# A change to a kernel

A Trainium2 kernel in Tile. Each change is traced through the code before it is run; then its result is given, and at the end why.

## The inputs

From the reference program:

~~~python
D_MODEL = 1024
BATCH = 1
SEQ = 1024
DEPTH = 2
DEC_BATCH = 1
DEC_SEQ = 32
PAST_LEN = 512
CHUNK = 64
N_EVEN = (DEPTH + 1) // 2
N_ODD = DEPTH // 2
PLE_DIM = 256
D_FF = -(-8 * D_MODEL // (3 * 256)) * 256
DEEPNORM_ALPHA = (2 * DEPTH) ** 0.25
DEEPNORM_BETA = (8 * DEPTH) ** -0.25
POOL_WIDTH = D_MODEL // 2
POOL_WINDOWS = (2, 4, 8, 16)
POOL_GROUP = POOL_WIDTH // len(POOL_WINDOWS)
POOL_HIST = max(POOL_WINDOWS) - 1
CONV_WIDTH = D_MODEL // 2
CONV_K = 3
EVEN_PROJ = POOL_WIDTH + 3 * CONV_WIDTH
SGU_WIDTH = D_MODEL // 2
SGU_BLOCK = 128
SGU_GROUPS = 4
SGU_GDIM = SGU_WIDTH // SGU_GROUPS
SSM_INNER = D_MODEL // 2
SSM_HEADDIM = 64
SSM_HEADS = SSM_INNER // SSM_HEADDIM
SSM_GROUPS = 2
SSM_STATE = 128
SSM_CONV_K = 4
SSM_XBC = SSM_INNER + 2 * SSM_GROUPS * SSM_STATE
ODD_PROJ = 2 * SGU_WIDTH + SSM_INNER + SSM_XBC + SSM_HEADS
MIX_WIDTH = D_MODEL
kernel_name = 'hybrid_pool_conv_sgu_ssd_stream_step'
_first_inputs = setup_inputs
~~~

The reference program's inputs, by name, type and shape:

~~~text
x_prompt: float32 [1, 1024, 1024]
x_sample: float32 [1, 32, 1024]
p_prompt: float32 [2, 1, 1024, 256]
p_sample: float32 [2, 1, 32, 256]
state_pool: float32 [1, 1, 15, 512]
state_conv: float32 [1, 1, 2, 512]
state_ssm_conv: float32 [1, 1, 3, 1024]
state_ssm: float32 [1, 1, 8, 64, 128]
w_in_even: float32 [1, 1024, 2048]
pool_mix_w: float32 [1, 4, 128, 128]
pool_scale: float32 [1, 512]
conv_w: float32 [1, 3, 512]
w_out_even: float32 [1, 1024, 1024]
w_in_odd: float32 [1, 1024, 2568]
sgu_w: float32 [1, 4, 128, 128]
sgu_b: float32 [1, 4, 128]
sgu_ln_g: float32 [1, 512]
sgu_ln_b: float32 [1, 512]
ssm_conv_w: float32 [1, 4, 1024]
ssm_conv_b: float32 [1, 1024]
ssm_dt_bias: float32 [1, 8]
ssm_a_log: float32 [1, 8]
ssm_d: float32 [1, 8]
ssm_norm_w: float32 [1, 512]
w_out_odd: float32 [1, 1024, 1024]
ln1_g: float32 [2, 1024]
ln1_b: float32 [2, 1024]
ln2_g: float32 [2, 1024]
ln2_b: float32 [2, 1024]
w_ff1: float32 [2, 1024, 2816]
w_ff3: float32 [2, 1024, 2816]
w_ff2: float32 [2, 2816, 1024]
w_ple: float32 [2, 256, 1024]
w_ple_gate: float32 [2, 1024, 1024]
~~~

## The kernel

This version passes the check below. Parts that the changes do not touch are left out, as marked.

~~~python
from contextlib import ExitStack
import numpy as np
import concourse.bass as bass
from concourse import mybir
F32 = mybir.dt.float32
F32R = mybir.dt.float32r
AF = mybir.ActivationFunctionType
ALU = mybir.AluOpType
PSUM = bass.MemoryType.PSUM
DRAM = bass.MemoryType.DRAM
P = 128
SEQ, DEC = 1024, 32
T = SEQ + DEC
D = 1024
KD = D // P
DFF = 2816
NF = DFF // P
NG = NF // 2
ALPHA = 4.0**0.25
EPS = 1e-5
CH = [(0, 384), (384, 384), (768, 288)]
TH = T // 2
WINDOWS = (2, 4, 8, 16)
DV = 520
UNIT = 2 * DV
LN_A, LN_B, LN_C, LN_D, LN_S = 4.0, 5.0, 2.0, 4.0, 1.0
SSD_US, SGU_US = 6.0, 6.0
WARM = 4
def tok_loc(tt):
    if tt < 6:
        return tt // 3, (tt % 3) * P, P
    if tt < 8:
        return 2, (tt - 6) * P, P
    return 2, 256, DEC
def col(ap, n):
    return ap.unsqueeze(2).to_broadcast([ap.shape[0], ap.shape[1], n])
class Weights:
    AHEAD = 4
    def __init__(self, nc, pool, order):
        self.nc, self.pool, self.count, self.rest = nc, pool, 0, None
        self.made, self.items, self.temps = [], self._make(order), None
    def place(self):
        self.count += 1
        self.rest = None
        return self.pool.tile([P, 2, T], F32R, tag="w", name=f"w{self.count}", bufs=4)
    def half(self):
        if self.rest is None:
            t = self.place()
            self.rest = t[:, :, TH:TH + 512]
            return t[:, :, 0:512]
        t, self.rest = self.rest, None
        return t
    def raw(self, src):
        self.count += 1
        raw = self.pool.tile([P, T], F32, tag="raw", name=f"raw{self.count}", bufs=2)[:, :src.shape[1]]
        self.nc.sync.dma_start(out=raw, in_=src)
        return raw
    def temp(self, n):
        self.count += 1
        return self.temps.tile([P, TH], F32, tag="bf", name=f"bf{self.count}", bufs=5)[:, :n]
    def split(self, t, x):
        hi, lo = t[:, 0, :], t[:, 1, :]
        self.nc.scalar.activation(hi, x, AF.Copy)
        self.nc.vector.tensor_tensor(lo, x, hi.bitcast(F32), op=ALU.subtract)
        return hi, lo
    def sub(self, a, b, op=ALU.subtract):
        t = self.temp(a.shape[1])
        self.nc.vector.tensor_tensor(t, a, b, op=op)
        return t
    def _make(self, order):
        for kind, key, src in order:
            if kind == "steps":
                yield from src()
            elif kind == "unit":
                raw = self.raw(src)
                yield key, 2, self.split(self.place()[:, :, :src.shape[1]], raw)
            elif kind == "22":
                yield key, 1, self.split(self.half(), self.raw(src[1][:, 512:1024]))
            else:
                r0, r1 = (self.raw(v) for v in src)
                a11, a12, a21, a22 = (r[:, h * 512:(h + 1) * 512] for r in (r0, r1) for h in range(2))
                own = lambda x: (key, 1, self.split(self.half(), x))
                if kind != "sums":
                    yield own(a11)
                if kind == "own":
                    yield own(a12)
                s1 = self.sub(a21, a22, ALU.add)
                s2 = self.sub(s1, a11)
                if kind != "own":
                    yield own(s2)
                    yield own(self.sub(a11, a21))
                    yield own(s1)
                if kind == "all":
                    yield own(a12)
                if kind != "sums":
                    yield own(self.sub(a12, s2))
                if kind == "all":
                    yield own(a22)
    def prefetch(self, n=AHEAD):
        while sum(m[1] for m in self.made) < n:
            item = next(self.items, None)
            if item is None:
                return
            self.made.append(item)
    def get(self, *keys):
        while len(self.made) < len(keys):
            self.made.append(next(self.items))
        out = []
        for key in keys:
            k, _, value = self.made.pop(0)
            assert k == key, (k, key)
            out.append(value)
        self.prefetch()
        return out
def plan(a, steps, ple):
    order = []
    def add(name, *ids):
        for i in ids:
            order.append(("unit", (name, i), a[name][i]))
    for layer in range(2):
        if layer == 0:
            add("w_in0", *range(16))
        else:
            for name, n in (("w_xbc", 8), ("w_dv", 4), ("w_u", 4), ("w_z", 4)):
                add(name, *range(n))
        add(f"w_out{layer}", *range(8))
        for f in range(2):
            add(f"w1_{layer}", f)
            add(f"w3_{layer}", f)
        def blocks(kind, g):
            for w in (1, 3):
                order.append((kind, (layer, w, g), [a[f"w{w}_{layer}"][2 * g + i] for i in range(2)]))
        for kind in ("own", "sums", "22"):
            blocks(kind, 1)
        for g in range(2, NG):
            blocks("all", g)
        order.append(("steps", None, lambda layer=layer: steps(layer)))
        order.append(("steps", None, lambda layer=layer: ple(layer)))
# ... lines 139 to 143 left out
    def __init__(self, kernel):
        super().__init__([None] * len(CH))
        self.kernel, self.pieces = kernel, [0] * len(CH)
    def __getitem__(self, c):
        while self.pieces[c] < KD // 2:
            self.kernel.step()
        return super().__getitem__(c)
class Kernel:
    def __init__(self, nc, tc, a):
        self.nc, self.tc, self.a = nc, tc, a
        self.pe_us, self.deferred = 0.0, []
    def defer(self, us, fn):
        self.deferred.append((self.pe_us + us, fn))
    def step(self):
        self.deferred.sort(key=lambda d: d[0])
        self.deferred.pop(0)[1]()
    def flush(self):
        while self.deferred:
            self.step()
    def passed(self, columns):
        self.pe_us += columns / 2400
        while self.deferred and min(d[0] for d in self.deferred) <= self.pe_us:
            self.step()
    def mm3(self, ps, w, sel, x, k, lo, n, first, last):
        nc = self.nc
        wh, wl = w[0][sel], w[1][sel]
        xh, xl = x[0][:, k, lo:lo + n], x[1][:, k, lo:lo + n]
        nc.tensor.matmul(ps, wh, xh, start=first, stop=False)
        nc.tensor.matmul(ps, wl, xh, start=False, stop=False)
        nc.tensor.matmul(ps, wh, xl, start=False, stop=last)
    def bank(self, tag="mm"):
        self.nbank = getattr(self, "nbank", 0) + 1
        return self.psum.tile([P, 512], F32, tag=tag, name=f"{tag}{self.nbank}", bufs=self.psum_bufs[tag])
    def feature_mm(self, w, x, c, kk=KD, sel=None, k0=0):
        n = CH[c][1]
        ps = self.bank()
        for k in range(kk):
            self.mm3(ps[:, :n], w, sel(k), x[c], k0 + k, 0, n, k == 0, k == kk - 1)
        self.passed(3 * kk * n)
        return ps
    @staticmethod
    def in_sel(k):
        return (slice(None), slice(k * P, (k + 1) * P))
    def build(self):
        nc, tc, a = self.nc, self.tc, self.a
        with ExitStack() as ctx:
            const = ctx.enter_context(tc.tile_pool(name="const", bufs=1))
            dram = ctx.enter_context(tc.tile_pool(name="dram", bufs=1, space=DRAM))
            ring = ctx.enter_context(tc.tile_pool(name="ring", bufs=1, side="right"))
# ... lines 193 to 195 left out
            self.stream = const.tile([P, KD, T], F32, name="stream")
# ... lines 197 to 204 left out
            cst = const.tile([P, 3 * P + 64], F32, name="cst")
# ... lines 206 to 208 left out
            prm = const.tile([P, 124], F32, name="prm")
# ... lines 210 to 216 left out
            self.mhalf = const.tile([P, 8], F32, name="mhalf")
            nc.vector.memset(self.mhalf, -0.5)
            self.rD = const.tile([P, 1], F32, name="rD")
# ... lines 220 to 223 left out
            self.spill = dram.tile([P, KD, T], F32, name="spill")
            self.acd = dram.tile([72, P], F32, name="acd")
            self.hidden = [dram.tile([P, 2, 2, NG, TH], F32, name=f"hidden{i}") for i in range(2)]
            for layer in range(2):
                (self.layer1_mixer if layer else self.layer0_mixer)(self.x)
                with ExitStack() as stack:
                    self.hp = stack.enter_context(tc.tile_pool(name=f"h{layer}", bufs=1, reuse_waits="tile"))
                    self.w.temps = self.hp
                    self.tail(layer)
                    self.tp = stack.enter_context(tc.tile_pool(name=f"t{layer}", bufs=1, reuse_waits="tile"))
                    self.psum = stack.enter_context(
                        tc.tile_pool(name=f"psb{layer}", bufs=1, space=PSUM, reuse_waits="tile")
# ... lines 236 to 240 left out
    def operand(self, name, dtype=F32R):
        self.xh, self.xl = (self.const.tile([P, KD, T], dtype, tag=f"x{q}", name=f"x{q}{name}", bufs=1) for q in "hl")
        self.x = [[x[:, :, t0:t0 + n] for x in (self.xh, self.xl)] for t0, n in CH]
    def split(self, x, ks, src):
        nc = self.nc
        nc.scalar.activation(x[0][:, ks, :], src, AF.Copy)
        nc.vector.tensor_tensor(x[1][:, ks, :], src, x[0][:, ks, :].bitcast(F32), op=ALU.subtract)
    def layer0_mixer(self, x):
        nc, tc, a = self.nc, self.tc, self.a
        W = 15 + SEQ + 15 + DEC
        with ExitStack() as ctx:
            mp = ctx.enter_context(tc.tile_pool(name="mix0", bufs=1, reuse_waits="tile"))
            self.psum = ctx.enter_context(
                tc.tile_pool(name="ps0", bufs=1, space=PSUM, reuse_waits="tile")
            )
            self.psum_bufs = {"mm": 6, "ms": 2}
            wg = mp.tile([P, 4, P], F32, name="wg")
            nc.sync.dma_start(out=wg, in_=a["pmix"])
            pool_out = mp.tile([P, 4, 30], F32, name="pool_out")
            conv_out = mp.tile([P, 4, 4], F32, name="conv_out")
            yf = [mp.tile([P, KD, CH[c][1]], F32, tag=f"yf{c}", name=f"yf{c}") for c in range(3)]
# ... lines 262 to 267 left out
            for g0 in (0, 2):
                units = self.w.get(("w_in0", g0), ("w_in0", g0 + 1))
                us = []
                for i in range(2):
                    u = mp.tile([P, W], F32, tag="u", name=f"u{g0 + i}", bufs=2)
# ... lines 273 to 275 left out
                for c, (t0, n) in enumerate(CH):
                    for w, u in zip(units, us):
                        ps = self.feature_mm(w, x, c, sel=self.in_sel)
                        if c < 2:
                            nc.scalar.activation(u[:, 15 + t0:15 + t0 + n], ps[:, :n], AF.Copy)
                        else:
                            nc.scalar.activation(u[:, 15 + t0:15 + SEQ], ps[:, :SEQ - t0], AF.Copy)
                            nc.scalar.activation(u[:, 30 + SEQ:W], ps[:, SEQ - t0:n], AF.Copy)
                for i, u in enumerate(us):
                    g = g0 + i
                    s, step = u, 1
                    while step < WINDOWS[g]:
                        s2 = mp.tile([P, W], F32, tag="s", name=f"s{g}_{step}", bufs=2)
                        nc.vector.tensor_tensor(
                            s2[:, 2 * step - 1:W], s[:, 2 * step - 1:W], s[:, step - 1:W - step], op=ALU.add
                        )
                        s, step = s2, 2 * step
                    d = mp.tile([P, T], F32, tag="d", name=f"d{g}", bufs=2)
                    r = 1.0 / WINDOWS[g]
# ... lines 295 to 300 left out
                    nc.vector.tensor_tensor(d[:, 0:16], d[:, 0:16], u[:, 15:31], op=ALU.subtract)
                    nc.scalar.activation(pool_out[:, g, 0:15], u[:, SEQ:SEQ + 15], AF.Copy)
                    nc.scalar.activation(pool_out[:, g, 15:30], u[:, W - 15:W], AF.Copy)
                    ds.append(d)
                    for c, (t0, n) in enumerate(CH):
                        ps = self.bank("ms")
                        nc.tensor.matmul(ps[:, :n], wg[:, g, :], d[:, t0:t0 + n], start=True, stop=True)
                        nc.scalar.activation(yf[c][:, g, :], ps[:, :n], AF.Copy, scale=self.pscale[:, g:g + 1])
            nc.scalar.dma_start(out=a["o_pool"], in_=pool_out)
            for i in range(4):
                units = self.w.get(*[("w_in0", 4 + 3 * i + j) for j in range(3)])
                chp = mp.tile([P, 4 + T], F32, tag="chp", name=f"chp{i}", bufs=2)
                nc.vector.memset(chp[:, 0:2], 0.0)
                nc.sync.dma_start(out=chp[:, 2 + SEQ:4 + SEQ], in_=a["hconv"][:, i, :])
                for c, (t0, n) in enumerate(CH):
                    pc, ph, pb = (self.feature_mm(w, x, c, sel=self.in_sel) for w in units)
                    cs = mp.tile([P, 384], F32, tag="cs", name=f"cs{i}_{c}", bufs=2)
                    nc.scalar.activation(cs[:, :n], pc[:, :n], AF.Copy)
                    parts = [(0, n, 2 + t0)] if c < 2 else [(0, SEQ - t0, 2 + t0), (SEQ - t0, n, 4 + SEQ)]
                    for s, e, o in parts:
                        nc.vector.tensor_tensor(chp[:, o:o + e - s], ph[:, s:e], cs[:, s:e], op=ALU.mult)
                    m = n if c < 2 else n + 2
                    cv = mp.tile([P, 384], F32, tag="cv", name=f"cv{i}_{c}", bufs=2)
                    nc.scalar.activation(cv[:, :m], chp[:, t0:t0 + m], AF.Copy, scale=self.cw[:, 0, i:i + 1])
                    for k in (1, 2):
                        nc.vector.scalar_tensor_tensor(
# ... lines 327 to 329 left out
                    for s, e, o in parts:
                        v = s if s == 0 else s + 2
                        nc.vector.tensor_tensor(yf[c][:, 4 + i, s:e], pb[:, s:e], cv[:, v:v + e - s], op=ALU.mult)
                nc.scalar.activation(conv_out[:, i, 0:2], chp[:, SEQ:SEQ + 2], AF.Copy)
                nc.scalar.activation(conv_out[:, i, 2:4], chp[:, 2 + T:4 + T], AF.Copy)
            nc.scalar.dma_start(out=a["o_conv"], in_=conv_out)
            for c in range(3):
                for k in range(0, KD, 2):
                    self.split(self.x[c], slice(k, k + 2), yf[c][:, k:k + 2, :])
    def layer1_mixer(self, x):
        nc, tc, a = self.nc, self.tc, self.a
        W = 3 + SEQ + 3 + DEC
        with ExitStack() as ctx:
            mp = ctx.enter_context(tc.tile_pool(name="mix1", bufs=1, reuse_waits="tile"))
            self.psum = ctx.enter_context(
                tc.tile_pool(name="ps1", bufs=1, space=PSUM, reuse_waits="tile")
# ... lines 346 to 348 left out
            row = mp.tile([P, 1560], F32, name="row")
# ... lines 350 to 353 left out
            self.ws = mp.tile([P, 4, P], F32, name="ws")
# ... lines 355 to 359 left out
            cout = mp.tile([P, KD, 6], F32, name="cout")
            self.eal = mp.tile([P, 8], F32, name="eal")
            nc.scalar.activation(self.eal, alog, AF.Exp)
            post = self.acc
            cp = tc.tile_pool(name="conv1", bufs=1, reuse_waits="tile")
            cpool = cp.__enter__()
            ws, pres = {}, {}
            for m, c in [(0, 0), (1, 0), (0, 1), (0, 2), (1, 1), (1, 2)] + [(m, c) for m in range(2, 8) for c in range(3)]:
                if c == 0:
                    (ws[m],) = self.w.get(("w_xbc", m))
                    pres[m] = cpool.tile([P, W], F32, tag="pre", name=f"pre{m}", bufs=2)
# ... lines 371 to 382 left out
                cv = cpool.tile([P, 384], F32, tag="scv", name=f"scv{m}_{c}", bufs=2)
# ... lines 384 to 402 left out
            self.sp = ctx.enter_context(tc.tile_pool(name="scan1", bufs=1, reuse_waits="tile"))
            self.u = [mp.tile([P, 4, CH[c][1]], F32, tag=f"u1{c}", name=f"u1{c}") for c in range(3)]
            self.ys = [mp.tile([P, 512], F32, tag=f"ys{tt}", name=f"ys{tt}") for tt in range(9)]
            self.xb = mp.tile([P, 72], F32, name="xb")
            nc.vector.memset(self.xb, 0.0)
            for (tt, c0), ps in self.token_mm("w_dv", x, DV, [(0, 264), (264, 256)]):
                _, _, L = tok_loc(tt)
                if c0 == 0:
                    v = self.sp.tile([P, 512], F32, tag="tmp", name=f"v{tt}", bufs=3)
# ... lines 412 to 420 left out
            for m in range(4):
                (w,) = self.w.get(("w_u", m))
                for c, (t0, n) in enumerate(CH):
                    ps = self.feature_mm(w, x, c, sel=self.in_sel)
                    g = self.sp.tile([P, 512], F32, tag="tmp", name=f"gu{m}_{c}", bufs=3)
# ... lines 426 to 430 left out
            for (tt, _), ps in self.token_mm("w_z", x, 512, [(0, 512)]):
                c, off, L = tok_loc(tt)
                z = self.sp.tile([P, 512], F32, tag="tmp", name=f"z{tt}", bufs=3)
# ... lines 434 to 445 left out
    def transposed(self, c):
        nc, y = self.nc, self.x[c]
        n = CH[c][1]
        for j in range(4):
            ps = self.bank("ms")
            for tt in range(9):
                cc, off, L = tok_loc(tt)
                if cc == c:
                    nc.tensor.transpose(
                        ps[:, off:off + L], self.ys[tt][:L, j * P:(j + 1) * P], self.ident[:L, :L]
                    )
            nc.scalar.activation(y[0][:, 4 + j, :], ps[:, :n], AF.Copy, scale=self.nw[:, j:j + 1])
            nc.vector.scalar_tensor_tensor(
                out=y[1][:, 4 + j, :], in0=ps[:, :n], scalar=self.nw[:, j:j + 1],
                in1=y[0][:, 4 + j, :].bitcast(F32), op0=ALU.mult, op1=ALU.subtract,
            )
    def token_mm(self, name, x, width, parts):
        nc = self.nc
        jobs = [(tt, c0, cols) for tt in range(9) for c0, cols in parts]
        units = self.w.get(*[(name, i) for i in range(3)])
        def some(job, ps, ks):
            tt, c0, cols = job
            c, off, L = tok_loc(tt)
            for k in ks:
                hi, lo = units[k // 2]
                s = slice((k % 2) * width + c0, (k % 2) * width + c0 + cols)
                xh, xl = x[c][0][:, k, off:off + L], x[c][1][:, k, off:off + L]
                o = ps[:L, :cols]
                nc.tensor.matmul(o, xh, hi[:, s], start=k == 0, stop=False)
                nc.tensor.matmul(o, xh, lo[:, s], start=False, stop=False)
                nc.tensor.matmul(o, xl, hi[:, s], start=False, stop=k == KD - 1)
            self.passed(3 * len(ks) * cols)
        at = 0
        while at < len(jobs):
            n = 3 if at in (0, len(jobs) - 3) else 1
            split = 6 if at == 0 else 4 if n == 3 else KD
            banks = [self.bank() for _ in range(n)]
            for ks in (range(split), range(split, KD))[:1 + (n > 1)]:
                if at == 0 and ks.start:
                    units += self.w.get((name, 3))
                for job, ps in zip(jobs[at:at + n], banks):
                    some(job, ps, ks)
                    if ks.stop == KD:
                        yield job[:2], ps
            at += n
    def softplus(self):
        nc, mp = self.nc, self.mp
        n = 72
        def t(name):
            return mp.tile([P, n], F32, tag=name, name=name)
        e, s, s2, q = t("sp_e"), t("sp_s"), t("sp_s2"), t("sp_q")
        nc.scalar.activation(e, self.xb, AF.Abs)
        nc.scalar.activation(e, e, AF.Exp, scale=-1.0)
        nc.vector.tensor_scalar(out=s, in0=e, scalar1=2.0, scalar2=None, op0=ALU.add)
        nc.vector.reciprocal(s, s)
        nc.vector.tensor_tensor(s, s, e, op=ALU.mult)
        nc.vector.tensor_tensor(s2, s, s, op=ALU.mult)
        nc.vector.tensor_scalar(out=q, in0=s2, scalar1=1.0 / 15, scalar2=None, op0=ALU.mult)
        for i in (13, 11, 9, 7, 5, 3):
            nc.vector.scalar_tensor_tensor(out=q, in0=q, scalar=1.0 / i, in1=s2, op0=ALU.add, op1=ALU.mult)
        nc.vector.scalar_tensor_tensor(out=q, in0=q, scalar=1.0, in1=s, op0=ALU.add, op1=ALU.mult)
        nc.vector.tensor_scalar(out=s, in0=self.xb, scalar1=0.0, scalar2=None, op0=ALU.max)
# ... lines 508 to 515 left out
    def decays(self):
        nc, mp = self.nc, self.mp
        ps = self.bank("ms")
        nc.tensor.matmul(ps[:, 0:64], self.tri, self.dta[:, 0:64], start=True, stop=True)
        nc.tensor.matmul(ps[:DEC, 64:72], self.tri[:DEC, :DEC], self.dta[:DEC, 64:72], start=True, stop=True)
        self.acum, self.ea = (mp.tile([P, 72], F32, tag=name, name=name) for name in ("acum", "ea"))
# ... lines 522 to 525 left out
        ps = self.bank("ms")
        nc.tensor.transpose(ps[:72, :P], self.acum, self.ident)
        rows = mp.tile([72, P], F32, name="acrows")
# ... lines 529 to 531 left out
    def ssd(self, tt):
# ... lines 533 to 537 left out
        def t(shape, tag, bufs=1):
            return self.sp.tile([P, *shape], F32, tag=tag, name=f"{tag}_{tt}", bufs=bufs)
        eb = t([8, P], "eb", 2)
        E = eb[:, :, :L]
# ... lines 542 to 544 left out
        E = E[:L]
# ... lines 546 to 567 left out
        bt = t([256], "bt", 2)
        nc.scalar.activation(bt[:L, :], cb[:L, 0:256], AF.Copy)
        E4 = eb[:L].rearrange("p (g r) t -> p g r t", g=2)[:, :, :, :L]
        cbm = t([2, P], "cbm")[:L, :, :L]
# ... lines 572 to 580 left out
    def ssd_out(self, tt, eb, xdt, xend, xD, bt, dcy):
# ... lines 582 to 586 left out
        def t(shape, tag, bufs=1):
            return self.sp.tile([P, *shape], F32, tag=tag, name=f"{tag}_{tt}", bufs=bufs)
# ... lines 589 to 597 left out
        nc.vector.tensor_tensor(y[:L], xD[:L], yi3, op=ALU.add)
        if h0 is not None:
            yo = self.bank("ms")
            for g in range(2):
# ... lines 602 to 615 left out
        h1 = t([8, 64], "h", 2)
        if h0 is None:
            nc.vector.tensor_copy(h1, sb3)
        else:
# ... lines 620 to 627 left out
    def gate(self, tt, z):
        nc = self.nc
        _, _, L = tok_loc(tt)
        y, z = self.ys[tt][:L, :], z[:L, :]
        def t(shape, tag, bufs=1):
            return self.sp.tile([P, *shape], F32, tag=tag, name=f"{tag}_{tt}", bufs=bufs)
# ... lines 634 to 642 left out
        for g in range(2):
            s = slice(g * 256, (g + 1) * 256)
            nc.scalar.activation(y[:, s], y[:, s], AF.Copy, scale=r[:L, g:g + 1])
    def sgu(self, tt, v):
        nc, a = self.nc, self.a
        c, off, L = tok_loc(tt)
        v = v[:L, :]
        st = self.sp.tile([P, 6], F32, tag="vst", name=f"vst{tt}", bufs=2)
        mv = self.sp.tile([P, 2], F32, tag="vmv", name=f"vmv{tt}", bufs=2)
# ... lines 652 to 663 left out
    def sgu_out(self, tt, v):
        nc = self.nc
        c, off, L = tok_loc(tt)
        ps = self.bank("ms")
        for g in range(4):
            nc.tensor.matmul(
                ps[:, g * L:(g + 1) * L], v[:, g * P:(g + 1) * P], self.ws[:L, g, :L], start=True, stop=True
            )
        ps3 = ps[:, :4 * L].rearrange("p (g t) -> p g t", g=4)
        nc.vector.tensor_tensor(self.u[c][:, :, off:off + L], ps3, self.bs[:, :, :L], op=ALU.add)
    def tail(self, layer):
        nc, tc = self.nc, self.tc
        with ExitStack() as ctx:
            self.lp = ctx.enter_context(tc.tile_pool(name=f"lna{layer}", bufs=1, reuse_waits="tile"))
            self.psum = ctx.enter_context(
                tc.tile_pool(name=f"psa{layer}", bufs=1, space=PSUM, reuse_waits="tile")
            )
            self.psum_bufs = {"mm": 6, "ms": 2}
            for g in range(layer, 2):
                units = self.w.get(*[(f"w_out{layer}", 4 * g + i) for i in range(4)])
                x = self.down(units, self.x, [4 * g + k for k in range(4)], 4, g == 0, 2 * layer if g else None)
            h = self.pair("c", layer, 0)
            ws = [self.w.get((f"w1_{layer}", f), (f"w3_{layer}", f)) for f in range(2)]
            for c, (t0, n) in enumerate(CH):
                for f in range(2):
                    pa, pb = (self.feature_mm(w, x, c, sel=self.in_sel) for w in ws[f])
                    hc = h[:, f, t0:t0 + n]
                    nc.scalar.activation(hc, pa[:, :n], AF.Silu)
                    nc.vector.tensor_tensor(hc, hc, pb[:, :n], op=ALU.mult)
            self.flush()
            self.keep(layer, 0, h)
    def pair(self, tag, layer, g):
        return self.hp.tile([P, 2, T], F32, tag=tag, name=f"{tag}{layer}_{g}")
    def keep(self, layer, g, h):
        for f in range(2):
            self.nc.sync.dma_start(
                out=self.hidden[layer][:, f, :, g, :], in_=h[:, f, :].rearrange("p (a t) -> p a t", a=2)
            )
    def up(self, layer):
        nc = self.nc
        t1, t2, t3 = (
            [t[:, o:o + 4, :] for o in (0, 4)] for t in (self.area(f"t{i}", f"sum{layer}", F32R) for i in (1, 2, 3))
        )
        lo, up, h1, h2 = slice(0, 4), slice(4, 8), slice(0, TH), slice(TH, T)
        b11, b21, b22, t4 = (
            [x[:, k, t] for x in (self.xh, self.xl)] for k, t in ((lo, h1), (up, h1), (up, h2), (lo, h2))
        )
        self.ops = {1: b11, 2: b21, 3: b22, 4: t4, 5: t1, 6: t2, 7: t3}
        self.begin(layer)
        last = self.block_sums(t1, t2, t3, t4)
        s, h = self.pair("s", layer, 1), self.pair("c", layer, 1)
        for dst, w in ((s, 1), (h, 3)):
            p1 = self.product((layer, w, 1), 1)
            for m, t in ((0, 0), (1, 0), (0, 1)):
                nc.scalar.activation(self.block(dst, m, t), p1, AF.Copy)
            self.add(dst, (0, 0), self.product((layer, w, 1), 2))
            self.add(dst, (0, 1), self.product((layer, w, 1), 3))
        for dst, w in ((s, 1), (h, 3)):
            p6 = self.product((layer, w, 1), 6)
            self.add(dst, (0, 1), p6)
            self.add(dst, (1, 0), p6)
            last(w - 1)
            self.add(dst, (1, 0), self.product((layer, w, 1), 7))
            last(w)
            p5 = self.product((layer, w, 1), 5)
            self.add(dst, (0, 1), p5)
            self.add(dst, (1, 1), p5, (1, 0))
        for dst, w in ((s, 1), (h, 3)):
            self.add(dst, (1, 0), self.product((layer, w, 1), 4))
            self.act(dst, s if w == 3 else None)
        self.keep(layer, 1, h)
        for g in range(2, NG):
            s = self.pair("s", layer, g)
            self.quad((layer, 1, g), s, None)
            h = self.pair("c", layer, g)
            self.quad((layer, 3, g), h, s, g == NG - 1)
            self.keep(layer, g, h)
    def area(self, tag, name, dtype=F32):
        return self.tp.tile([P, 8, TH], dtype, tag=tag, name=f"{tag}{name}", bufs=1)
    def block_sums(self, t1, t2, t3, t4):
        st, w = self.stream, self.w
        def split(parts, k, x):
            hi, lo = (p[:, k, :] for p in parts)
            self.nc.scalar.activation(hi, x, AF.Copy)
            self.nc.vector.tensor_tensor(lo, x, hi.bitcast(F32), op=ALU.subtract)
        b = [[st[:, i, t:t + TH] for i in (k, k + 4) for t in (0, TH)] for k in range(4)]
        for k, (b11, b12, b21, b22) in enumerate(b):
            x = w.sub(b22, b12)
            split(t3, k, x)
            split(t2, k, w.sub(x, b11, ALU.add))
        for k, (b11, b12, b21, b22) in enumerate(b):
            split(t1, k, w.sub(b12, b11))
        def last(k):
            b11, b12, b21, b22 = b[k]
            hi, lo = (v[:, k, :].bitcast(F32) for v in t2)
            split(t4, k, w.sub(w.sub(b21, hi), lo))
        return last
    def product(self, key, i):
        nc, x = self.nc, self.ops[i]
        (w,), ps = self.w.get(key), self.quads()
        for k in range(4):
            ks = slice(k * P, (k + 1) * P)
            for j, (q, r) in enumerate(((0, 0), (1, 0), (0, 1))):
                for a in range(2):
                    nc.tensor.matmul(
                        ps[:, a, :TH // 2], w[q][:, ks], x[r][:, k, a * TH // 2:(a + 1) * TH // 2],
                        start=k == 0 and j == 0, stop=k == 3 and j == 2,
                    )
        self.passed(12 * TH)
        return ps[:, :, :TH // 2]
    @staticmethod
    def block(dst, m, t):
        return dst[:, m, t * TH:(t + 1) * TH].rearrange("p (a t) -> p a t", a=2)
    def add(self, dst, at, ps, to=None):
        self.nc.vector.tensor_tensor(self.block(dst, *at), self.block(dst, *(to or at)), ps, op=ALU.add)
    def act(self, dst, gate):
        nc = self.nc
        for m, t in ((1, 1), (0, 0), (0, 1), (1, 0)):
            x = self.block(dst, m, t)
            if gate is None:
                nc.scalar.activation(x, x, AF.Silu)
            else:
                nc.vector.tensor_tensor(x, x, self.block(gate, m, t), op=ALU.mult)
    def quad(self, key, dst, gate, last=False):
        nc = self.nc
        nc.scalar.activation(self.block(dst, 0, 0), self.product(key, 1), AF.Copy)
        self.add(dst, (0, 1), self.product(key, 6), (0, 0))
        if last:
            self.load(1)
        self.add(dst, (1, 0), self.product(key, 7), (0, 1))
        if last:
            self.load(2)
        p5 = self.product(key, 5)
        if last:
            self.load(3)
        self.add(dst, (0, 1), p5)
        self.add(dst, (1, 1), p5, (1, 0))
        self.add(dst, (0, 0), self.product(key, 2))
        self.add(dst, (0, 1), self.product(key, 3))
        self.add(dst, (1, 0), self.product(key, 4))
        self.act(dst, gate)
    def quads(self):
        self.nbank = getattr(self, "nbank", 0) + 1
        return self.psum.tile([P, 2, 512], F32, tag="q", name=f"q{self.nbank}", bufs=self.psum_bufs["q"])
    ORDER = (1, 7, 6, 4, 5, 2, 3)
    def begin(self, layer):
        tiles = self.tiles = {}
        tags = "t2", "t3", "t1"
        def find(name):
            if name not in tiles:
                if name in tags:
                    tiles[name] = self.area(name, f"down{layer}")
                else:
                    self.operand(f"down{layer}", F32)
                    tiles["xh"], tiles["xl"] = self.xh, self.xl
            return tiles[name]
        def rows(spec):
            return [
                ("x" + q, k + i, slice(t * TH, (t + 1) * TH)) for q, k, t, n in spec for i in range(n)
            ]
        def row(i):
            return tags[i // 8], i % 8, slice(0, TH)
        self.find = find
        self.places = {
            "b1": [row(2 * j) for j in range(NG)],
            "y": [row(2 * j + 1) for j in range(NG)],
            "b12": rows([("h", 0, 0, 4), ("l", 0, 0, 4), ("h", 4, 0, 2), ("l", 4, 0, 1)]),
            "b22": rows([("h", 4, 1, 4), ("l", 4, 1, 4), ("h", 0, 1, 2), ("l", 0, 1, 1)]),
            "z": rows([("h", 6, 0, 2), ("l", 6, 0, 2), ("h", 2, 1, 2), ("l", 2, 1, 2), ("l", 5, 0, 1), ("l", 1, 1, 1)])
            + [row(22)],
        }
# ... lines 835 to 838 left out
        self.raws, queue = {}, []
        def load(due, at, name, src, j, n):
            def go():
                if at is None:
                    raw = self.w.raw(src[:, j:j + n, :].rearrange("p j m -> p (j m)"))
                    for i in range(n):
                        self.raws[name, j + i] = raw[:, i * 512:(i + 1) * 512]
                    return
                cols = src.shape[2]
                where = self.places[at][j:j + n]
                tile, row, tok = where[0]
                if n == 2 and where[1][0] == tile and where[1][2] == tok:
                    step = where[1][1] - row
                    out = find(tile)[:, row:row + step + 1:step, tok][:, :, :cols]
                    self.nc.sync.dma_start(out=out, in_=src[:, j:j + 2, :])
                else:
                    for i, (tile, row, tok) in enumerate(where):
                        self.nc.sync.dma_start(out=find(tile)[:, row, tok][:, :cols], in_=src[:, j + i, :])
            queue.append((due, go))
        for j in range(0, NG, 2):
# ... lines 859 to 866 left out
        for first, what in ((22, (None,)), (33, ("b1", None)), (55, ("y",))):
            for j in range(0, NG, 2):
                n = min(2, NG - j)
                for at in what:
                    name = {"b1": "b21", "y": "12", None: "22"}[at]
                    src = moving[name] if name[0] == "b" else weight[name]
                    load(10 + first + j - (5 if at is None else 10), at, name, src, j, n)
        self.queue = sorted(queue, key=lambda q: q[0])
    def load(self, now):
        while self.queue and self.queue[0][0] <= now:
            self.queue.pop(0)[1]()
    def steps(self, layer):
        nc, w = self.nc, self.w
        def at(name, j):
            tile, row, tok = self.places[name][j]
            r = self.find(tile)[:, row, tok]
            return r[:, 0:512] if name in "yz" else r
        def to(out, a, b, op=ALU.subtract):
            nc.vector.tensor_tensor(out, a, b, op=op)
            return out
        for i in self.ORDER:
            for j in range(NG):
                b1, b12, b22, y, z = (at(n, j) for n in ("b1", "b12", "b22", "y", "z"))
                place = w.place()
                t, s = place[:, :, 0:TH], place[:, :, TH:TH + 512]
                if i == 1:
                    x, v = b1, y
                elif i == 7:
                    x, v = to(b12, b22, b12), to(z, y, z)
                elif i == 6:
                    x, v = to(b12, b12, b1, ALU.add), to(z, self.raws["22", j], z)
                elif i == 4:
                    x, v = w.sub(b1, b12), self.raws["22", j]
                elif i == 5:
                    x, v = w.sub(b22, b12), w.sub(z, y, ALU.add)
                elif i == 2:
                    x, v = b1, y
# ... lines 904 to 906 left out
                if i == 2:
                    to(y, y, z)
                yield (layer, i, j), 2, (t, s)
    def final(self, layer):
        nc, st = self.nc, self.stream
# ... lines 912 to 914 left out
        def out(i, t, m):
            return st[:, 4 * i + m, t * TH:(t + 1) * TH].rearrange("p (a t) -> p a t", a=2)
# ... lines 917 to 919 left out
        for i in self.ORDER:
            ps = [self.quads() for _ in range(4)]
            groups = [(0, 1)] + [(j,) for j in range(2, NG - 2)] + [(NG - 2, NG - 1)]
            for js in groups:
                self.load(10 + self.step_no)
                self.step_no += len(js)
                ops = self.w.get(*[(layer, i, j) for j in js])
                for _ in range(min(2, len(later))):
                    later.pop(0)()
                for m in range(4):
                    ms = slice(m * P, (m + 1) * P)
                    for j, (x, v) in zip(js, ops):
                        for n, (q, r) in enumerate(((0, 0), (1, 0), (0, 1))):
                            for a in range(2):
                                nc.tensor.matmul(
                                    ps[m][:, a, :TH // 2], v[q][:, ms], x[r][:, a * TH // 2:(a + 1) * TH // 2],
                                    start=j == 0 and n == 0, stop=j == NG - 1 and n == 2,
                                )
                    self.passed(3 * TH * len(js))
                    if js[-1] < NG - 1:
                        continue
                    p = ps[m][:, :, :TH // 2]
                    for b in begins.get(i, ()):
                        o = out(*b, m)
                        nc.vector.scalar_tensor_tensor(out=o, in0=o, scalar=ALPHA, in1=p, op0=ALU.mult, op1=ALU.add)
                    for b in adds.get(i, ()):
                        o = out(*b, m)
                        nc.vector.tensor_tensor(o, o, p, op=ALU.add)
                    if i == 1:
                        nc.scalar.activation(u[:, m], p, AF.Copy)
                    if i == 7:
                        nc.scalar.activation(u7[:, m], p, AF.Copy)
                    if i == 6:
                        nc.vector.tensor_tensor(u[:, m], u[:, m], p, op=ALU.add)
                    if i == 3 and m == 0:
                        self.operand(f"gate{layer}")
                        self.done2 = [0, 0]
                    if i == 3 and m == 1:
                        self.norm2(layer, 0)
                        self.passed(0)
            def plus(o, a, b):
                later.append(lambda: nc.vector.tensor_tensor(o, a, b, op=ALU.add))
# ... lines 962 to 971 left out
            if i == 2:
                assert not later
                later += [lambda m=m: self.sums2(0, (m,)) for m in range(8)]
        def second():
            self.sums2(1, range(8))
            self.defer(LN_A, lambda: self.norm2(layer, 1))
        self.then = second
    def sums2(self, t, ms):
        nc = self.nc
        S, Q, *sq = (self.row(i) for i in (0, 2, 4, 6))
        for m in ms:
# ... lines 983 to 985 left out
            if m == 0:
                z0 = z
                continue
            if m == 1:
                z0 = self.stream[:, 0, t * TH:(t + 1) * TH]
            nc.vector.tensor_tensor(S, z0 if m == 1 else S, z, op=ALU.add)
            nc.vector.tensor_tensor(Q, Q, o, op=ALU.add)
    def norm2(self, layer, t):
        tok = slice(t * TH, (t + 1) * TH)
        x = [v[:, :, tok] for v in (self.xh, self.xl)]
        self.norm(
            2 * layer + 1, t, [self.row(i) for i in (0, 2)], self.stream[:, :, tok], x, TH, self.done2,
            0, [self.row(i) for i in (8, 10, 22, 23, 4, 6)],
        )
    def evacuate(self, c, m, ps, first):
        nc, acc = self.nc, self.acc[c][:, m, :]
        if first:
            nc.vector.scalar_tensor_tensor(out=acc, in0=acc, scalar=ALPHA, in1=ps, op0=ALU.mult, op1=ALU.add)
        else:
            nc.vector.tensor_tensor(acc, acc, ps, op=ALU.add)
    def ple(self, layer):
        out = []
        for f in range(2):
            t = self.w.place() if f else self.hp.tile([P, 2, T], F32R, tag="c", name=f"c{layer}p")
            out.append(self.w.split(t, self.w.raw(self.a["pT"][layer][:, f, :])))
        yield ("p", layer), 2, out
    def embed(self, layer):
        nc, a = self.nc, self.a
        (pe,) = self.w.get(("p", layer))
        rows = [*range(1, 22, 2), *range(12, 21, 2)]
        def token_half(x, k, t, b):
            return [v[:, k, t * TH + b * TH // 2:t * TH + (b + 1) * TH // 2] for v in x]
        for m in range(KD):
            if m % 4 == 0:
                (w,) = self.w.get((f"w_ple{layer}", m // 4))
            for t in range(2):
                ps = self.quads()
                for k in range(2):
                    o = (k * 4 + m % 4) * P
                    for i, (q, r) in enumerate(((0, 0), (1, 0), (0, 1))):
                        for b in range(2):
                            nc.tensor.matmul(
                                ps[:, b, :TH // 2], w[q][:, o:o + P], pe[k][r][:, t * TH + b * TH // 2:t * TH + (b + 1) * TH // 2],
                                start=k == 0 and i == 0, stop=k == 1 and i == 2,
                            )
                self.passed(6 * TH)
                nc.scalar.activation(
                    self.row(rows[2 * m + t]).rearrange("p (a t) -> p a t", a=2), ps[:, :, :TH // 2], AF.Copy
                )
        dst = self.spill if layer == 0 else a["o_y"]
        for t in range(2):
# ... lines 1037 to 1040 left out
            for m in range(KD):
                (w,) = self.w.get((f"w_gate{layer}", m))
                ps = self.quads()
                for k in range(KD):
                    ks = slice(k * P, (k + 1) * P)
                    for i, (q, r) in enumerate(((0, 0), (1, 0), (0, 1))):
                        for b in range(2):
                            nc.tensor.matmul(
                                ps[:, b, :TH // 2], w[q][:, ks], token_half((self.xh, self.xl), k, t, b)[r],
                                start=k == 0 and i == 0, stop=k == KD - 1 and i == 2,
                            )
                self.passed(3 * KD * TH)
# ... lines 1053 to 1060 left out
            if layer == 0:
                tok = slice(t * TH, (t + 1) * TH)
                x = [v[:, :, tok] for v in (self.xh, self.xl)]
                for k in range(0, KD, 2):
                    self.split(x, slice(k, k + 2), self.stream[:, k:k + 2, tok])
    def products(self, ps, units, src, ks, c, m, js):
        kk, n = len(ks), CH[c][1]
        mm = 8 // kk
        for j in js:
            o = (j * mm + m % mm) * P
            self.mm3(
                ps[:, :n], units[m // mm], (slice(None), slice(o, o + P)), src[c], ks[j], 0, n, j == 0, j == kk - 1
            )
        self.passed(3 * len(js) * n)
    def down(self, units, src, ks, kk, first, ln=None):
        mm = 8 // kk
        out = Later(self)
        for c, (t0, n) in enumerate(CH):
            S = None
            for ui, w in enumerate(units):
# ... lines 1081 to 1085 left out
                if ln is not None:
                    S = self.sums(ln, c, ui, S)
# ... lines 1088 to 1091 left out
    def sums(self, ln, c, i, S):
        nc = self.nc
        n = CH[c][1]
        def t(tag):
            return self.lp.tile([P, 2, 384], F32, tag=tag, name=f"{tag}{ln}_{c}_{i}", bufs=2)[:, :, :n]
# ... lines 1097 to 1109 left out
    def norm(self, ln, c, S, acc, x, n, done, wait=LN_A, rows=None):
# ... lines 1111 to 1114 left out
        def stats(st, i):
            for j, o in enumerate(tiles):
                nc.tensor.matmul(
                    st[:, nt * i + j:nt * i + j + 1], S[i][:, o:o + P], self.rD, start=True, stop=True
                )
        def first():
            st = self.quads()[:, 0, :] if rows else self.bank("ms")
            stats(st, 0)
            self.defer(LN_S, lambda: second(st))
        def second(st):
            stats(st, 1)
            sm = lp.tile([P, 2, nt], F32, tag="sm", name=f"sm{ln}_{c}", bufs=2)
            rn = lp.tile([P, 2, nt], F32, tag="rn", name=f"rn{ln}_{c}", bufs=2)
# ... lines 1128 to 1135 left out
            for i in range(2):
                for j in range(0, nt, 3):
# ... lines 1138 to 1140 left out
                    else:
                        d = lp.tile([P, 3 * P], F32, tag=f"dg{i}", name=f"dg{ln}_{c}_{i}", bufs=1)
# ... lines 1143 to 1148 left out
        def spread(ps, dg, t, end):
            t0 = t
            while t < end:
                tail = t >= full * P
                j = full if tail else t // P
                upto = min(end, n if tail else min(full, j // 3 * 3 + 3) * P)
                o = t - tiles[j] + j % 3 * P
                nc.tensor.matmul(
                    ps[:, t - t0:upto - t0], self.ones, dg[j // 3][:, o:o + upto - t], start=True, stop=True
                )
                t = upto
# ... lines 1160 to 1188 left out
def _units(w, kk, perm=None):
    K, M = w.shape
    mm = 8 // kk
    v = w.reshape(K // (P * kk), kk, P, M // (P * mm), mm, P)
    v = v.transpose(0, 3, 2, 1, 4, 5).reshape(-1, P, kk * mm * P)
    return v if perm is None else v[perm]
def _cols(v):
    v = v.reshape(*v.shape[:-1], v.shape[-1] // P, P)
    return np.moveaxis(v, -1, 0)
def _layout(i):
    f = {}
    def feat(x):
        return x.T.reshape(-1, P, x.shape[0]).transpose(1, 0, 2)
# ... lines 1202 to 1213 left out
    def paired(w):
        return w.reshape(4, 2, P, -1).transpose(0, 2, 1, 3).reshape(4, P, -1)
# ... lines 1216 to 1254 left out
_OUTS = {
# ... lines 1256 to 1258 left out
def kernel(**inputs):
# ... lines 1260 to 1265 left out
    for name, v in arrays.items():
        a[name] = nc.dram_tensor(name, v.shape, F32, kind="ExternalInput").ap()
    for name, shape in _OUTS.items():
        a[name] = nc.dram_tensor(name, shape, F32, kind="ExternalOutput").ap()
# ... lines 1270 to 1272 left out
    def rows(v):
        return np.ascontiguousarray(v.transpose(2, 1, 0)).reshape(v.shape[2], -1)
# ... lines 1275 to 1282 left out
~~~

## The check

Each version is built for the chip and then run in the instruction-level simulator with its race detector on. The run must end, and the outputs must be finite and agree with the reference within bounds. A version can fail by a data race, a semaphore race, a deadlock, NaN or inf, wrong values, a read of memory that it has not written, or a refusal by the build. The simulator fills memory that was never written with NaN and refuses most reads of bytes that still belong to an earlier tile. Tile gives a tile its slot at its first write; tiles of one tag take their slots in the order in which the code first writes them, while other ready work may be reordered; a deadlock over slots is found when the kernel is built. The race detector takes semaphore waits and drains, with what follows from them, as order. Queue order serves between TensorE's matmuls and transposes, except in the row-tile case below; on another engine it does not order a compute instruction's write after an earlier compute instruction's read, whatever the distance. It also counts as data races, when nothing orders them, two engines on one PSUM bank and 32-partition quadrant, reads included; two matmuls from different row tiles of one tiling mode into one bank and quadrant; and two Pool instructions in which different Q7 cores both read or both write the same 16 partitions, the cores being counted from each operand's start partition. A wait on an engine's compute instruction covers its earlier compute instructions. Most reads of SBUF or PSUM bytes last written under another tensor's name are refused, padding included.

## Change 1, to the kernel above

~~~diff
--- before.py
+++ after.py
@@ -82,20 +82,21 @@
                 own = lambda x: (key, 1, self.split(self.half(), x))
                 if kind != "sums":
                     yield own(a11)
-                if kind == "own":
                     yield own(a12)
                 s1 = self.sub(a21, a22, ALU.add)
                 s2 = self.sub(s1, a11)
-                if kind != "own":
-                    yield own(s2)
-                    yield own(self.sub(a11, a21))
+                if kind == "own":
+                    yield own(self.sub(a12, s2))
+                    continue
+                yield own(s2)
+                if kind == "all":
                     yield own(s1)
-                if kind == "all":
-                    yield own(a12)
-                if kind != "sums":
-                    yield own(self.sub(a12, s2))
-                if kind == "all":
-                    yield own(a22)
+                yield own(self.sub(a11, a21))
+                if kind == "sums":
+                    yield own(s1)
+                    continue
+                yield own(self.sub(a12, s2))
+                yield own(a22)
     def prefetch(self, n=AHEAD):
         while sum(m[1] for m in self.made) < n:
             item = next(self.items, None)
@@ -715,7 +716,7 @@
         for dst, w in ((s, 1), (h, 3)):
             p1 = self.product((layer, w, 1), 1)
             for m, t in ((0, 0), (1, 0), (0, 1)):
-                nc.scalar.activation(self.block(dst, m, t), p1, AF.Copy)
+                self.copy(dst, (m, t), p1)
             self.add(dst, (0, 0), self.product((layer, w, 1), 2))
             self.add(dst, (0, 1), self.product((layer, w, 1), 3))
         for dst, w in ((s, 1), (h, 3)):
@@ -729,8 +730,10 @@
             self.add(dst, (0, 1), p5)
             self.add(dst, (1, 1), p5, (1, 0))
         for dst, w in ((s, 1), (h, 3)):
+            gate = s if w == 3 else None
             self.add(dst, (1, 0), self.product((layer, w, 1), 4))
-            self.act(dst, s if w == 3 else None)
+            for at in ((1, 1), (0, 0), (0, 1), (1, 0)):
+                self.act(dst, at, gate)
         self.keep(layer, 1, h)
         for g in range(2, NG):
             s = self.pair("s", layer, g)
@@ -758,50 +761,62 @@
             hi, lo = (v[:, k, :].bitcast(F32) for v in t2)
             split(t4, k, w.sub(w.sub(b21, hi), lo))
         return last
-    def product(self, key, i):
+    def product(self, key, i, ps=None):
         nc, x = self.nc, self.ops[i]
-        (w,), ps = self.w.get(key), self.quads()
+        (w,), add = self.w.get(key), ps is not None
+        ps = ps if add else self.quads()
         for k in range(4):
             ks = slice(k * P, (k + 1) * P)
             for j, (q, r) in enumerate(((0, 0), (1, 0), (0, 1))):
                 for a in range(2):
                     nc.tensor.matmul(
                         ps[:, a, :TH // 2], w[q][:, ks], x[r][:, k, a * TH // 2:(a + 1) * TH // 2],
-                        start=k == 0 and j == 0, stop=k == 3 and j == 2,
+                        start=not add and k == 0 and j == 0, stop=k == 3 and j == 2, skip_group_check=add,
                     )
         self.passed(12 * TH)
-        return ps[:, :, :TH // 2]
+        return ps
     @staticmethod
     def block(dst, m, t):
         return dst[:, m, t * TH:(t + 1) * TH].rearrange("p (a t) -> p a t", a=2)
-    def add(self, dst, at, ps, to=None):
-        self.nc.vector.tensor_tensor(self.block(dst, *at), self.block(dst, *(to or at)), ps, op=ALU.add)
-    def act(self, dst, gate):
-        nc = self.nc
-        for m, t in ((1, 1), (0, 0), (0, 1), (1, 0)):
-            x = self.block(dst, m, t)
-            if gate is None:
-                nc.scalar.activation(x, x, AF.Silu)
-            else:
-                nc.vector.tensor_tensor(x, x, self.block(gate, m, t), op=ALU.mult)
+    @staticmethod
+    def used(ps):
+        return ps[:, :, :TH // 2]
+    def copy(self, dst, at, ps):
+        self.nc.scalar.activation(self.block(dst, *at), self.used(ps), AF.Copy)
+    def add(self, dst, at, ps, src=None):
+        self.nc.vector.tensor_tensor(
+            self.block(dst, *at), self.block(dst, *(src or at)), self.used(ps), op=ALU.add
+        )
+    def act(self, dst, at, gate, ps=None):
+        nc, x = self.nc, self.block(dst, *at)
+        src = x if ps is None else self.used(ps)
+        if gate is None:
+            nc.scalar.activation(x, src, AF.Silu)
+        else:
+            nc.vector.tensor_tensor(x, src, self.block(gate, *at), op=ALU.mult)
     def quad(self, key, dst, gate, last=False):
-        nc = self.nc
-        nc.scalar.activation(self.block(dst, 0, 0), self.product(key, 1), AF.Copy)
-        self.add(dst, (0, 1), self.product(key, 6), (0, 0))
+        u = self.product(key, 1)
+        self.copy(dst, (0, 0), u)
+        self.add(dst, (0, 0), self.product(key, 2))
+        self.act(dst, (0, 0), gate)
+        self.product(key, 6, u)
+        self.copy(dst, (0, 1), u)
         if last:
             self.load(1)
-        self.add(dst, (1, 0), self.product(key, 7), (0, 1))
+        v = self.product(key, 5)
+        self.copy(dst, (1, 1), v)
+        self.product(key, 7, u)
+        self.add(dst, (1, 1), u)
+        self.act(dst, (1, 1), gate)
         if last:
             self.load(2)
-        p5 = self.product(key, 5)
+        self.product(key, 3, v)
+        self.add(dst, (0, 1), v)
+        self.act(dst, (0, 1), gate)
         if last:
             self.load(3)
-        self.add(dst, (0, 1), p5)
-        self.add(dst, (1, 1), p5, (1, 0))
-        self.add(dst, (0, 0), self.product(key, 2))
-        self.add(dst, (0, 1), self.product(key, 3))
-        self.add(dst, (1, 0), self.product(key, 4))
-        self.act(dst, gate)
+        self.product(key, 4, u)
+        self.act(dst, (1, 0), gate, u)
     def quads(self):
         self.nbank = getattr(self, "nbank", 0) + 1
         return self.psum.tile([P, 2, 512], F32, tag="q", name=f"q{self.nbank}", bufs=self.psum_bufs["q"])
~~~

### Trace

1. The hunks, in order.
 - `_make`: the order of yielded weight halves for kinds "own", "sums" and "all". Tags "w", "bf" and "raw".
 - `up`: `p1` goes through `self.copy`, and `self.act` is called per block.
 - `product`: optional `ps`, `start=not add and ...`, `skip_group_check=add`; it returns the whole [P,2,512] tile.
 - Helpers: `used`, `copy`, `add(..., src)`, `act(dst, at, gate, ps)`.
 - `quad`: product order 1,2,6,5,7,3,4; `u` and `v` are accumulated in PSUM; `load(1..3)` move.

2. Does each weight half meet its product? The old "all" order a11, s2, a11-a21, s1, a12, a12-s2, a22 went with products 1,6,7,5,2,3,4. So 1=a11, 2=a12, 3=a12-s2, 4=a22, 5=s1, 6=s2, 7=a11-a21.
 - New "all": a11, a12, s2, s1, a11-a21, a12-s2, a22, that is 1,2,6,5,7,3,4. The new `quad` calls 1,2,6,5,7,3,4.
 - "own": a11, a12, a12-s2, then `continue`; `up` calls 1,2,3.
 - "sums": s2, a11-a21, s1; `up` calls 6,7,5.
 The assert in `get` compares only (layer, w, g), so it would not catch a swap; the hand match does.

3. Do the rings still close? Halves per block stay 3, 3, 1 and 7, twice each. Four halves are made ahead. For current half p, half p+4 lies in a tile whose slot, four tiles back, holds halves no later than p-3, already used by earlier products. The "bf" ring of 5 takes s1, s2, a11-a21, a12-s2 per block. The next block's second temp reuses the slot of s1, whose split was written earlier. The raws end with the a22 split, before the next block's DMA. No wait points forward.

4. Algebra of `quad`, old against new.
 - Block (0,0): old p1+p2. New: copy of u=p1, then add p2, then act.
 - Block (0,1): old p1+p6+p5+p3. New: u becomes p1+p6 and is copied; v=p5 becomes p5+p3 and is added.
 - Block (1,1): old p1+p6+p7+p5. New: copy of v while v=p5, then add u=p1+p6+p7.
 - Block (1,0): old p1+p6+p7+p4. New: u with p4 added, read by `act` directly.
 The copy of v for (1,1) is written before product 3 changes v, and the copy of u for (0,1) before product 7. Sums agree; only fp32 rounding order differs.

5. Does PSUM accumulate over an interrupted group? Product 1 starts with k=0, j=0 for a=0 and a=1. The tile is two 2 KiB banks per partition, so each `start` clears and then sets the bits of its own bank, columns 0..263. Products 6, 7 and 4 have `start` False and hit the same columns. The Trainium skill states that a matmul without `first_mm` adds where the bit is set, that `last_mm` has no observable effect, and that a synchronised partial read is allowed. Between them, product 2 and product 5 start in other live tiles, hence other banks, so the bits of u survive. The reopened group after `stop` is the case for which `skip_group_check=add` is passed; False on the first product leaves its ordinary check in place.

6. Could a reader of u collide with the next matmul into u? First trip: ACT copy of p1, then PE writes product 6 into the same tile. Tile tracks the write after the read and gives it a semaphore. Then ACT copy, PE product 7, DVE add, PE product 4, then ACT Silu or DVE multiply. Readers on different engines are always separated by a PE product that waits for the first. For v: PE, ACT copy, PE product 3, DVE add. All matmuls of `product` use 128 rows, so no second row tile appears. Closed.

7. PSUM slots: a `quad` now takes three tiles (u, p2, v), u and v living long. `final` holds four quads at once with the same tag and pool, so at least four slots exist. p2 is freed by its add. The next quad's u takes a free slot, and its p2 or v needs a tile whose last reader was written earlier. No cycle through slots.

8. Operand legality: `act` with a gate and with `ps` has in0 from PSUM and in1 `block(gate, *at)` in SBUF: one PSUM tensor input on VectorE, output fp32 SBUF. Shapes are [P,2,264] throughout. Silu from PSUM is what `tail` issues too, and the Trainium skill lists ScalarE as a PSUM reader. `add` and `copy` all receive the whole tile and apply `used`, in `up` as well. `(w,), add = self.w.get(key), ps is not None` unpacks correctly.

9. Gate data: quad for w=1 finishes all four Silu blocks of s before the w=3 quad multiplies. Each h block is final when its act runs: (0,0) after p2, (1,1) after u, (0,1) after v, (1,0) last. In `up` the loop still visits (1,1),(0,0),(0,1),(1,0). `keep` follows all of them.

10. The moved loads, in the last quad. `tags` is t2, t3, t1; ops 6, 7, 5 read t2, t3, t1. New sequence: 1, 2, 6, load(1), 5, 7, load(2), 3, load(3), 4. If loads 1, 2, 3 overwrite t2, t3, t1 in turn, each comes after its product. Products 3 and 4 read only xh/xl views, and the older placement of load(3) preceded 2, 3, 4 also. All three loads still stand between `keep` of g=9 and `keep` of g=10.

11. Does a prefetched step read a place before its load? After the 4th get (product 5), 3 halves remain, so step j=0 of i=1 is generated; after the 6th (product 3), step j=1. Load(1) precedes the first; previously load(2) did too. With i=1, x and v are `b1` and `y` of j=0 and 1: rows 0,1 and 2,3 of t2, the tile freed by product 6. The due numbers are set in left-out lines, so they cannot be read; the row layout puts these rows in the area that load(1) can fill. b12, b22 and z are only sliced there; `operand` allocates without writing, and `self.ops` keeps its older views.

12. Weighing. Weight order, sums, bits, slots and operands all close. The riskiest new access is the matmul with `start` False into u after ACT has read it; step 5's set bits in a bank of its own and step 6's tracked write after read close it. The remaining doubt is the unseen due numbers behind step 11. Forecast: the version passes.

Verdict before the run: it passes the check (chance of passing: 87 in 100).

### Result

The version passed the check. It also gave the right result on a Trainium2 chip.

## Why change 1 passed

A near version read memory that it had not written, or went out of bounds:

~~~text
RuntimeError: Attempt to read data for sbuf tensor s0_1_3010 (id: 173) accessed memory that's potentially conflicting with
  - yf1_135 (line 262, 
~~~

From that version to this one:

~~~diff
--- before.py
+++ after.py
@@ -784,7 +784,7 @@
     def copy(self, dst, at, ps):
         self.nc.scalar.activation(self.block(dst, *at), self.used(ps), AF.Copy)
-    def add(self, dst, at, ps, to=None):
+    def add(self, dst, at, ps, src=None):
         self.nc.vector.tensor_tensor(
-            self.block(dst, *(to or at)), self.block(dst, *at), self.used(ps), op=ALU.add
+            self.block(dst, *at), self.block(dst, *(src or at)), self.used(ps), op=ALU.add
         )
     def act(self, dst, at, gate, ps=None):
@@ -802,8 +802,8 @@
         self.product(key, 6, u)
         self.copy(dst, (0, 1), u)
+        if last:
+            self.load(1)
         v = self.product(key, 5)
         self.copy(dst, (1, 1), v)
-        if last:
-            self.load(1)
         self.product(key, 7, u)
         self.add(dst, (1, 1), u)
~~~

The change most easily breaks in the reworked `add`. In `up`, the three copies of `p1` fill blocks (0,0), (1,0) and (0,1) of `s` and `h`. Block (1,1) gets its first write from `self.add(dst, (1, 1), p5, (1, 0))`. That is safe because `add` writes `self.block(dst, *at)` and reads `self.block(dst, *(src or at))`: it reads (1,0), filled earlier, and writes (1,1).

The near version exchanged the two, so the same call wrote (1,0) and read (1,1), which nothing had written. Its message names `s0_1_3010`, the tile that `pair("s", 0, 1)` names `s0_1`, whose bytes still belong to `yf1`. The deciding rule, a refused read of bytes that belong to an earlier tile, comes from the check and the message; the order of writes comes from the code.

The second hunk guards another read. The get for product 5 leaves three halves, so `prefetch` builds the first step of i=1, which reads `b1` and `y` in `t2`. `self.load(1)` now precedes that get; in the near version it followed. That read before its load is likely a second fault there, but not run, and the due numbers are left out.

Inside `quad`, `self.copy(dst, (1, 1), v)` fills (1,1) before the add.

The trace in hindsight. The forecast was right. Step 11 followed the load order as far as the printed lines go, and step 4 closed block (1,1) in `quad`, but no step tested the direction of `add`'s `src` in `up`, where the near version failed; step 12 ranked the PSUM accumulation as riskiest instead.

Step 3 is false in "takes s1, s2, a11-a21, a12-s2 per block": four temps hold for "all" only; "own" and "sums" take three each, "22" none. So "The next block's second temp reuses the slot of s1" holds only after an "all" block. Also false there: "The raws end with the a22 split"; "own" ends with a12-s2 and "sums" with a11-a21 as last reads. The ring still closes.

Steps 10 and 11 rested on left-out due numbers, and step 5 on the meaning of `skip_group_check`; the pass on simulator and chip settles those doubts for this version.

To carry over. When a helper's optional block argument changes between destination and source, run each caller by hand and confirm the block it reads was written first. When loads move among weight gets, count which get makes the prefetch read the loaded rows.
